# A change to a kernel

A Trainium2 kernel in Tile. Each change is traced through the code before it is run; then its result is given, and at the end why.

## The inputs

From the reference program:

~~~python
D_MODEL = 1024
BATCH = 1
SEQ = 1024
DEPTH = 1
GRID_W = 64
CTX_LEN = 256
MLSTM_HEADS = 4
MLSTM_DH = 128
MLSTM_W = MLSTM_HEADS * MLSTM_DH
MLSTM_CHUNK = 64
QK_CONV = 3
N_GATES = 4 * MLSTM_HEADS
ATTN_HEADS = 8
KV_HEADS = 2
ATTN_DH = 64
ATTN_W = ATTN_HEADS * ATTN_DH
KV_W = KV_HEADS * ATTN_DH
GQA_GROUP = ATTN_HEADS // KV_HEADS
WINDOW = 128
ATTN_BLOCK = 128
ROPE_BASE = 10000.0
ROPE_AXIS_PAIRS = ATTN_DH // 4
MIX_W = MLSTM_W + ATTN_W
IN_SPLITS = (2 * MLSTM_W, 3 * MLSTM_W, 4 * MLSTM_W, 4 * MLSTM_W + N_GATES,
             4 * MLSTM_W + N_GATES + ATTN_W, 4 * MLSTM_W + N_GATES + ATTN_W + KV_W)
IN_COLS = 4 * MLSTM_W + N_GATES + ATTN_W + 2 * KV_W
D_FF = 2816
FFN_CONV = 3
EPS = 1e-6
POOL_WINDOWS = (2, 4, 8, 16)
POOL_GROUP = D_MODEL // 8
POOL_WIDTH = len(POOL_WINDOWS) * POOL_GROUP
DIL_PAIRS = ((128, 1), (512, 4), (2048, 16))
DIL_HEADS_PER_GROUP = 4
DIL_HEADS = len(DIL_PAIRS) * DIL_HEADS_PER_GROUP
DIL_HEAD_DIM = 64
REL_BUCKETS = 32
def setup_inputs(seed=0):
    out = dict(first_inputs(seed))
    for name, value in second_inputs(seed + 1).items():
        if name != "x":
            out[name + "_2"] = value
    return out
def setup_inputs(seed=0):
    import zlib
    import numpy as np
    out = dict(_drawn_inputs(seed))
    spreads = {}
    factors = {'ctx': 2.746,
     'norm_mix': 8.0,
     'norm_ffn': 7.132,
     'qk_conv_b': 64.0,
     'mlstm_norm': 8.0,
     'attn_sink': 8.0,
     'ffn_conv_b': 8.0,
     'attn_norm_g_2': 4.157,
     'pool_scale_2': 6.547,
     's5_a_re_2': 64.0,
     's5_a_im_2': 28.352,
     's5_log_dt_2': 30.144,
     's5_b_re_2': 40.448,
     's5_b_im_2': 39.688,
     's5_c_re_2': 40.776,
     's5_c_im_2': 39.776,
     'ffn_norm_g_2': 13.094,
     'final_norm_g_2': 8.019,
     'rel_bias_2': 3.092}
    for name, (base, spread) in spreads.items():
        noise = np.random.default_rng([zlib.crc32(name.encode()), seed]).standard_normal(out[name].shape)
        drawn = base * np.exp(spread * noise) if base else spread * noise
        out[name] = jnp.asarray(drawn.astype(out[name].dtype))
    for name, factor in factors.items():
        out[name] = (out[name] * factor).astype(out[name].dtype)
    return out
~~~

## The kernel

This version passes the check below. Parts that the changes do not touch are left out, as marked.

~~~python
import math
from contextlib import ExitStack
import numpy as np
import concourse.bass as bass
import concourse.tile as tile
from concourse import mybir
F32 = mybir.dt.float32
F32R = mybir.dt.float32r
BF16 = mybir.dt.bfloat16
AF = mybir.ActivationFunctionType
ALU = mybir.AluOpType
AX = mybir.AxisListType
PSUM = bass.MemoryType.PSUM
DRAM = bass.MemoryType.DRAM
P = 128
D = 1024
T = 1024
HT = 512
KC = D // P
SLOT = 8 * 129
NCTX = 256
EPS = 1e-6
NEG = -1e30
TWO_PI_PARTS = (6.28125, float(np.float32(0.0019353071)) , 2 * math.pi - 6.28125 - float(np.float32(0.0019353071)))
LN2_PARTS = (0.693359375, -2.12194440e-4)
PIECES1 = (5, 5, 4, 4, 4)
def fm(w):
    k, m = w.shape
    return np.ascontiguousarray(
        w.reshape(k // P, P, m // P, P).transpose(2, 1, 0, 3).reshape(m // P, P, k)
    )
def cols(v):
    return np.ascontiguousarray(v.reshape(-1, P).T)
CONST_W = {}
def const_f32():
    parts = []
    idx = np.arange(P)
    ident = np.eye(P)
    parts.append(("ident", ident))
    parts.append(("nident", -ident))
    parts.append(("rev", ident[::-1]))
    parts.append(("triu", (idx[:, None] <= idx[None, :]) * 1.0))
    parts.append(("tril", (idx[:, None] >= idx[None, :]) * 1.0))
    q, c = idx[:, None], idx[None, :]
    z = np.zeros((P, P))
    prev = np.where(c >= q, 0.0, NEG)
    nxt = np.where(c <= q, 0.0, NEG)
    parts.append(("wmask", np.concatenate([z, z, prev, z, nxt], 1)))
    p = np.arange(P)
    d_, i_, h_ = p // 64, (p % 64) // 4, p % 4
    parts.append(("sel8", (d_ * 4 + h_)[:, None] == np.arange(8)[None, :]))
    parts.append(("oh16", i_[:, None] == np.arange(16)[None, :]))
    selt = np.zeros((P, P))
# ... lines 54 to 65 left out
CONST = const_f32()
# ... lines 67 to 75 left out
        ax, half, i = d // 32, (d % 32) // 16, d % 16
# ... lines 77 to 107 left out
def layout(i):
    A = {}
# ... lines 110 to 117 left out
    W = 512
# ... lines 119 to 133 left out
    A["small"] = np.ascontiguousarray(
        np.concatenate(
            [
                cols(i["norm_mix"][0]),
                cols(i["norm_ffn"][0]),
                cols(i["final_norm"]),
                cols(cw[0]),
                cols(cw[1]),
# ... lines 142 to 161 left out
    o1, o2, o3 = 512, 512 + 3 * 768, 512 + 3 * 768 + 1536
    A["w_sbqk"] = fm(w2[:, o2 : o2 + 1024])
    A["w_sbv"] = np.ascontiguousarray(w2[:, o2 + 1024 : o3].reshape(KC, P, 512))
    wd = w2[:, o1:o2].reshape(D, 3, 3, 256)
    A["w_dqk"] = np.concatenate([fm(wd[:, :2, g].reshape(D, 512)) for g in range(3)], 0)
# ... lines 167 to 197 left out
SM = {}
_o = 0
for _n, _w in (
    ("norm_mix", 8),
    ("norm_ffn", 8),
    ("final_norm", 8),
    ("cw0", 8),
    ("cw1", 8),
# ... lines 206 to 215 left out
class Kern:
    def __init__(self, ctx, tc, A, OUT, dbg):
        self.ctx, self.tc, self.nc, self.A, self.OUT, self.dbg = ctx, tc, tc.nc, A, OUT, dbg
        self.n = 0
        pool = lambda name, bufs, **k: ctx.enter_context(tc.tile_pool(name=name, bufs=bufs, **k))
        self.cp = pool("cp", 1)
        self.wp = pool("wp", 2)
        self.s4 = pool("s4", 31)
        self.sm = pool("sm", 3)
        self.mm = pool("mm", 2, space=PSUM)
        self.ax = pool("ax", 4, space=PSUM)
        self.dp = pool("dp", 1, space=DRAM)
    def nm(self, s):
        self.n += 1
        return f"{s}_{self.n}"
    def big(self, name="t", dt=F32):
        return self.slot(name, dt)[:, 0:T]
    def slot(self, name="t", dt=F32):
        return self.s4.tile([P, SLOT], dt, tag="s4", name=self.nm(name))
    def small(self, w, name="c", bufs=None):
        return self.sm.tile([P, w], F32, tag=f"sm{w}", name=self.nm(name), bufs=bufs or 4)
    def pmm(self):
        return self.mm.tile([P, T], F32, tag="mm", name=self.nm("mm"))
    def pax(self, w=512):
        return self.ax.tile([P, w], F32, tag="ax", name=self.nm("ax"))
    def c(self, name):
        o, w = CONST_W[name]
        return self.const[:, o : o + w]
    def smc(self, name, j):
        o, w = SM[name]
        return self.smalls[:, o + j : o + j + 1]
    def fill(self):
        if self.todo:
            b, m = self.todo.pop(0)
            self.gd[b, m] = self.spill("gd", self.gate(b, m))
    def setup(self):
        self.gd, self.todo = {}, [(b, m) for b in range(4) for m in range(KC)]
        nc, cp, A = self.nc, self.cp, self.A
# ... lines 254 to 256 left out
        self.const = cp.tile([P, CONST.shape[1]], F32, name="const")
        nc.sync.dma_start(self.const, A["const"])
        n = A["small"].shape[1]
        self.smalls = cp.tile([P, n], F32, name="smalls")
        nc.sync.dma_start(self.smalls, A["small"])
        self.ones = cp.tile([P, P], F32, name="ones")
        nc.vector.memset(self.ones, 1.0)
        self.identb = cp.tile([P, P], BF16, name="identb")
        nc.vector.tensor_copy(self.identb, self.c("ident"))
    def load_w(self, src, kw):
        nc = self.nc
        w = self.wp.tile([P, kw], F32, tag="w", name=self.nm("w"), bufs=3)
        nc.sync.dma_start(w, src)
        hi = self.wp.tile([P, kw], F32R, tag="wh", name=self.nm("wh"))
        lo = self.wp.tile([P, kw], F32R, tag="wl", name=self.nm("wl"))
        nc.scalar.activation(hi, w, AF.Copy)
        nc.vector.tensor_tensor(lo, w, hi.bitcast(F32), ALU.subtract)
        return hi, lo
    def gemm(self, hi, lo, targets, first=True, last=True, k0=0):
        nc = self.nc
        n = len(targets[0][1])
        for k in range(n):
            wh = hi[:, (k0 + k) * P : (k0 + k + 1) * P]
            wl = lo[:, (k0 + k) * P : (k0 + k + 1) * P]
            s = first and k == 0
            e = last and k == n - 1
            for ps, xh, xl in targets:
                nc.tensor.matmul(ps, lhsT=wh, rhs=xh[k], start=s, stop=False)
            for ps, xh, xl in targets:
                nc.tensor.matmul(ps, lhsT=wh, rhs=xl[k], start=False, stop=False)
            for ps, xh, xl in targets:
                nc.tensor.matmul(ps, lhsT=wl, rhs=xh[k], start=False, stop=e)
    def halves(self, ts):
        return [[t[:, h * HT : (h + 1) * HT] for t in ts] for h in range(2)]
    def xtargets(self, ps, xh, xl):
        return [(ps[:, h * HT : (h + 1) * HT], xh[h], xl[h]) for h in range(2)]
    def half_tiles(self, n, name, dt=F32R):
        out = []
        for k in range(0, n, 2):
            t = self.big(name, dt)
            out += [t[:, 0:HT], t[:, HT:T]]
        return out[:n]
    def split(self, src, hi, lo, scale=None):
        nc = self.nc
        if scale is None:
            nc.scalar.activation(hi, src, AF.Copy)
            nc.vector.tensor_tensor(lo, src, hi.bitcast(F32), ALU.subtract)
        else:
            nc.scalar.activation(hi, src, AF.Copy, scale=scale)
            nc.vector.scalar_tensor_tensor(lo, src, scale, hi.bitcast(F32), ALU.mult, ALU.subtract)
    def rsqrt(self, y, v, w):
        nc = self.nc
        I32 = mybir.dt.int32
        g = self.sm.tile([P, w], I32, tag=f"smi{w}", name=self.nm("rg"))
# ... lines 311 to 315 left out
        for _ in range(3):
            nc.vector.tensor_tensor(t, y, y, ALU.mult)
            nc.vector.tensor_tensor(t, t, hv, ALU.mult)
            nc.vector.scalar_tensor_tensor(y, t, 1.5, y, ALU.add, ALU.mult)
    def sumsq(self, acc, x, first, g=None, eng=None):
        nc = self.nc
        kw = {} if g is None else {"scale": g}
        if first:
            nc.scalar.activation(acc, x, AF.Square, **kw)
        else:
            sq = self.big("sq")[:, : x.shape[-1]]
            nc.scalar.activation(sq, x, AF.Square, **kw)
            (eng or nc.vector).tensor_tensor(acc, acc, sq, ALU.add)
    def colsum(self, acc):
        nc = self.nc
        nb = acc.shape[-1] // P
        ps = self.pax(2 * nb)
        for b in range(nb):
            nc.tensor.matmul(ps[:, 2 * b : 2 * b + 2], lhsT=acc[:, b * P : (b + 1) * P], rhs=self.ones[:, 0:2], start=True, stop=True)
        return ps[:, 0 : 2 * nb : 2]
    def bcast(self, out, y):
        nc = self.nc
        nb = out.shape[-1] // P
        ps = self.pax()
        for b in range(nb):
            nc.tensor.matmul(ps[:, b * P : (b + 1) * P], lhsT=y[:, b : b + 1].to_broadcast([P, P]), rhs=self.c("ident"), start=True, stop=True)
        nc.scalar.activation(out, ps[:, : nb * P], AF.Copy)
    def rstd(self, out, acc):
        nc = self.nc
        nb = acc.shape[-1] // P
        v, y = self.small(nb, "v"), self.small(nb, "y")
        nc.vector.tensor_scalar(v, self.colsum(acc), 1.0 / D, EPS, ALU.mult, ALU.add)
        self.rsqrt(y, v, nb)
        self.bcast(out, y)
    def rstd_twice(self, out1, out2, acc, accg):
        nc = self.nc
        nb = acc.shape[-1] // P
        v, r1, r2, w = (self.small(nb, n) for n in ("v", "r1", "r2", "w"))
        cg = self.colsum(accg)
        nc.vector.tensor_scalar(v, self.colsum(acc), 1.0 / D, EPS, ALU.mult, ALU.add)
        self.rsqrt(r1, v, nb)
        nc.vector.tensor_tensor(w, r1, r1, ALU.mult)
        nc.vector.tensor_tensor(w, cg, w, ALU.mult)
        nc.vector.tensor_scalar(w, w, 1.0 / D, EPS, ALU.mult, ALU.add)
        self.rsqrt(r2, w, nb)
        nc.vector.tensor_tensor(r2, r2, r1, ALU.mult)
        self.bcast(out2, r2)
        self.bcast(out1, r1)
    def norm_split(self, x, r, g, s, hi, lo, eng=None):
        nc = self.nc
        w = x.shape[-1]
        t = self.big("nt")[:, :w]
        if s is None:
            nc.vector.scalar_tensor_tensor(t, x, g, r, ALU.mult, ALU.mult)
        else:
            (eng or nc.vector).tensor_tensor(t, x, r, ALU.mult)
            nc.scalar.activation(t, t, AF.Identity, scale=g, bias=s)
        nc.scalar.activation(hi, t, AF.Copy)
        nc.vector.tensor_tensor(lo, t, hi.bitcast(F32), ALU.subtract)
    def dump(self, name, ap):
        if self.dbg and name in self.dbg:
            self.nc.sync.dma_start(self.dbg[name], ap)
    def ada_setup(self, pp, n):
        nc, A = self.nc, self.A
        t = pp.tile([P, D], F32, name="csil") if n == "c" else pp.tile([P, T], F32, tag="wtl", name=self.nm("csil"), bufs=4)
        nc.sync.dma_start(t, A[n][0].partition_broadcast(P))
        nc.scalar.activation(t, t, AF.Silu)
        return t
    def ada_cols(self, mt, c, out, pool=None):
        nc = self.nc
        b = self.badaT[:, mt : mt + 1]
        if pool:
            w, s = pool.tile([P, D], F32, tag="wtl", name=self.nm("wa"), bufs=4), self.small(1, "ac")
            nc.sync.dma_start(w, self.A["w_ada"][mt])
            nc.gpsimd.tensor_tensor(w, w, c, ALU.mult)
            nc.scalar.activation(w, w, AF.Copy, accum_out=s)
            nc.gpsimd.tensor_tensor(out[:, mt : mt + 1], s, b, ALU.add)
        else:
            w = self.wp.tile([P, D], F32, tag="w", name=self.nm("wa"), bufs=3)
            nc.sync.dma_start(w, self.A["w_ada"][mt])
            junk = self.sm.tile([P, D], BF16, tag="junk", name=self.nm("junk"), bufs=1)
            nc.vector.tensor_tensor_reduce(junk, w, c, 1.0, b, ALU.mult, ALU.add, out[:, mt : mt + 1])
    def block1_mix(self):
        nc, tc, A = self.nc, self.tc, self.A
        ex = ExitStack()
        ep = ex.enter_context(tc.tile_pool(name="b1", bufs=1))
        ex2 = ExitStack()
        pp = ex2.enter_context(tc.tile_pool(name="b1p", bufs=1))
        self.badaT = self.cp.tile([P, 48], F32, name="badaT")
        self.adaT = self.cp.tile([P, 48], F32, name="adaT")
        self.adaC = self.cp.tile([P, 16], F32, name="adaC")
        gmix = lambda t, k: nc.vector.tensor_tensor(t[:, 8 + k : 9 + k], t[:, 8 + k : 9 + k], self.smc("norm_mix", k), ALU.mult)
        csil = self.ada_setup(pp, "c")
        xs = [self.big("x") for _ in range(KC)]
        acc, rx = self.big("acc"), self.big("rx")
        halves = [slice(h * HT, (h + 1) * HT) for h in range(2)]
        load = lambda k, sl: nc.sync.dma_start(xs[k][:, sl], A["xT"][k * P : (k + 1) * P, sl])
        for k in range(KC):
            last = load(k, halves[0])
        after = ExitStack()
        after.enter_context(tc.issue_after(last.ins))
        self.setup()
        for h, sl in enumerate(halves):
# ... lines 419 to 445 left out
        def project(m, ch=None, cl=None):
            hi, lo = ready.pop(m, None) or self.load_w(A["w_fm1"][m], D)
            ps = self.pmm()
            tg = self.xtargets(ps, hh2, hl2)
            pc = None
            if ch:
                pc = self.pax()[:, :NCTX]
                tg.append((pc, ch, cl))
            self.gemm(hi, lo, tg)
            return ps, pc
        def rope(ps):
            s, r = self.big("ro"), self.big("rot")
            nc.vector.stream_shuffle(r, ps, mask=[(j + 16) % 32 for j in range(32)])
            nc.vector.tensor_tensor(s, ps, cos, ALU.mult)
            nc.vector.tensor_tensor(r, r, sin, ALU.mult)
            nc.vector.tensor_tensor(s, s, r, ALU.add)
            return s
        def silu_conv(y, ps, w, j):
            self.conv3(y, ps, w, "cw", "cb", j)
            nc.scalar.activation(y, y, AF.Silu)
# ... lines 466 to 498 left out
        kc0 = ep.tile([P, NCTX], F32, name="kc0")
        kc1 = ep.tile([P, NCTX], F32, name="kc1")
        nc.gpsimd.memset(kc0, 0.0)
        nc.gpsimd.memset(kc1, 0.0)
        ps, pc = project(16, ch, cl)
# ... lines 504 to 506 left out
        gb = ep.tile([P, 16], F32, name="gb")
        nc.sync.dma_start(gb, A["gate_b"][0].partition_broadcast(P))
        G = ep.tile([P, 2, 2, 16, 4], F32, name="G")
# ... lines 510 to 515 left out
        for c0, cw, per in ((384, 272, 3), (0, 384, 2)):
            wth, wtl = [], []
            for k0 in range(0, KC, per):
                nk = min(per, KC - k0)
                w = self.wp.tile([P, nk * cw], F32, tag="w", name=self.nm("wt"), bufs=3)
                nc.sync.dma_start(w.rearrange("p (k c) -> p k c", k=nk), A["w_tm"][k0 : k0 + nk, :, c0 : c0 + cw].rearrange("k p c -> p k c"))
                hi, lo = self.slot("wth", F32R)[:, : nk * cw], pp.tile([P, T], F32R, tag="wtl", name=self.nm("wtl"), bufs=4)[:, : nk * cw]
# ... lines 523 to 525 left out
            for b in range(10):
# ... lines 527 to 540 left out
                v = ep.tile([P, P], F32, tag="va", name=self.nm("va"), bufs=10)
# ... lines 542 to 553 left out
        for h in range(4):
            for m in (h, 4 + h):
# ... lines 556 to 560 left out
                if m < 4:
                    y = ep.tile([P, NCTX], F32, tag="kc", name=self.nm("kc"), bufs=4)
# ... lines 563 to 570 left out
        mp = ex.enter_context(tc.tile_pool(name="b1m", bufs=1))
# ... lines 572 to 577 left out
        xs = [self.big("x") for _ in range(KC)]
        def out(m, h):
            x = xs[m][:, h * HT : (h + 1) * HT]
            nc.sync.dma_start(x, A["xT"][m * P : (m + 1) * P, h * HT : (h + 1) * HT])
            hi, lo = self.load_w(A["w_out"][m], D)
            ps = self.pmm()[:, 0:HT]
            self.gemm(hi, lo, [(ps, yh[h], yl[h])])
            nc.vector.scalar_tensor_tensor(x, ps, self.adaT[:, 16 + m : 17 + m], x, ALU.mult, ALU.add)
        hh, hl = self.finish(xs, out, lambda k: (self.adaT[:, 32 + k : 33 + k], self.adaT[:, 24 + k : 25 + k]))
# ... lines 587 to 590 left out
    def finish(self, xs, out, gain):
        acc, r = self.big("acc"), self.big("r")
        hh, hl = [], []
        def norm(k, h):
            sl = slice(h * HT, (h + 1) * HT)
            g, s = gain(k)
            self.norm_split(xs[k][:, sl], r[:, sl], g, s, hh[h][k], hl[h][k])
        for h in range(2):
            sl = slice(h * HT, (h + 1) * HT)
            for m in range(KC):
                out(m, h)
                self.sumsq(acc[:, sl], xs[m][:, sl], m == 0)
                if h == 1:
                    norm(m, 0)
            hh.append(self.half_tiles(KC, "hh"))
            hl.append(self.half_tiles(KC, "hl"))
            self.rstd(r[:, sl], acc[:, sl])
        for k in range(KC):
            norm(k, 1)
# ... lines 610 to 626 left out
    def window(self, ep, qd, kd, kc0, kc1, va):
        nc, A = self.nc, self.A
        ID = self.c("ident")
# ... lines 630 to 639 left out
        sink = ep.tile([P, 8], F32, name="sink")
# ... lines 641 to 644 left out
        def scores(n, v):
            lo_, hi_ = span(n)
            nk = 2 + hi_ - lo_
            W = nk * P
# ... lines 649 to 651 left out
            for j in range(4):
                ps = self.pmm()
                nc.tensor.matmul(ps[:, 0:256], lhsT=q[j][:, tq], rhs=kc[v], start=True, stop=True)
                nc.tensor.matmul(ps[:, 256:512], lhsT=q[j][:, tq], rhs=kx[v][:, lo_ * P : (lo_ + 2) * P], start=True, stop=True)
                if nk == 5:
                    nc.tensor.matmul(ps[:, 512:640], lhsT=q[j][:, tq], rhs=kx[v][:, (lo_ + 2) * P : hi_ * P], start=True, stop=True)
                if (2 * n + v) % 2:
                    s = self.wp.tile([P, D], F32, tag=("w", "w", "wh", "wl")[j], name=self.nm("ws"), bufs=3 if j < 2 else 2)
                else:
                    s = ep.tile([P, 640], F32, tag="ws", name=self.nm("ws"), bufs=4)
# ... lines 662 to 674 left out
            for j in range(4):
                nc.scalar.activation(ss[j][:, :W], ss[j][:, :W], AF.Exp, scale=0.125, bias=nm[:, j : j + 1], accum_out=den[:, j : j + 1])
            nc.vector.tensor_tensor(den, den, es, ALU.add)
            nc.vector.reciprocal(den, den)
# ... lines 679 to 681 left out
        def values(n, v, ss):
# ... lines 683 to 686 left out
            for k in range(nk):
# ... lines 688 to 690 left out
                t = self.sm.tile([P, 512], F32, tag="it", name=self.nm("pt"), bufs=2)
                if k % 2:
                    nc.vector.tensor_copy(t, pt)
                else:
                    nc.scalar.activation(t, pt, AF.Copy)
                vb = va[k] if k < 2 else va[2 + lo_ + k - 2]
                nc.tensor.matmul(pv[hp, :], lhsT=vb[:, hp], rhs=t, start=k == 0, stop=k == nk - 1)
            for j in range(4):
                nc.scalar.activation(q[j][hp, n * P : (n + 1) * P], pv[hp, j * P : (j + 1) * P], AF.Copy)
        ss = scores(*units[0])
        for i, u in enumerate(units):
# ... lines 702 to 706 left out
    def gtile(self, fp, j):
        if j < 3:
            return fp.tile([P, T], F32R, tag="g", name=self.nm("g"), bufs=6)
        return self.big("g", F32R)
    def conv3(self, y, ps, w, wn, bn, j):
        nc = self.nc
        nc.scalar.activation(y[:, :w], ps[:, :w], AF.Identity, scale=self.smc(wn + "1", j), bias=self.smc(bn, j))
        nc.vector.scalar_tensor_tensor(y[:, 1:w], ps[:, 0 : w - 1], self.smc(wn + "0", j), y[:, 1:w], ALU.mult, ALU.add)
        nc.vector.scalar_tensor_tensor(y[:, 0 : w - 1], ps[:, 1:w], self.smc(wn + "2", j), y[:, 0 : w - 1], ALU.mult, ALU.add)
    def mlstm(self, ep, km, kc, qm, vx, so, G):
        nc = self.nc
        ID, ones = self.c("ident"), self.ones
        t128 = lambda n: ep.tile([P, P], F32, tag="t_" + n, name=self.nm(n))
# ... lines 720 to 733 left out
        R = self.pax(256)
# ... lines 735 to 757 left out
        M = t128("M")
# ... lines 759 to 767 left out
        nc.vector.tensor_tensor(emt, cums, q[:, 0:128], ALU.add)
        nc.scalar.activation(emt, emt, AF.Exp, scale=-1.0)
        nc.vector.tensor_copy(m0b, q[:, 128:256])
        nc.vector.tensor_tensor(wst, b, q[:, 256:384], ALU.subtract)
# ... lines 772 to 776 left out
        for n in ("mfwd", "mbwd"):
            mk = ep.tile([P, P], BF16, tag=n, name=self.nm(n))
# ... lines 779 to 785 left out
        for h in range(4):
# ... lines 787 to 795 left out
            for d in range(2):
                t = self.big("kw").rearrange("p (n e) -> p n e", n=8)
                tc_ = ep.tile([P, 2, P], F32, tag="kwc", name=self.nm("kwc"), bufs=2)
                kw.append([tc_[:, n, :] for n in range(2)] + [t[:, n, :] for n in range(8)])
            for g in range(3):
                nn = 4 if g < 2 else 2
                for d in range(2):
                    for n in range(g * 4, g * 4 + nn):
# ... lines 804 to 811 left out
                        else:
                            nc.scalar.activation(kw[d][n], src, AF.Copy, scale=wst[:, c : c + 1])
            yield
            st = []
            for d in range(2):
                S = self.slot("st").rearrange("p (n e) -> p n e", n=8)
                prev = None
                for i0 in range(0, 9, 3):
# ... lines 820 to 824 left out
                    for i in range(i0, i0 + 3):
                        o = (i - i0) * 129
                        c = col(d, i, h)
                        if i == 0:
                            dst = ep.tile([P, 129], F32, tag="st0", name=self.nm("st0"), bufs=2)
# ... lines 830 to 836 left out
            PT, QI = [], []
# ... lines 838 to 840 left out
            for half in range(2):
# ... lines 842 to 845 left out
                for d in range(2):
# ... lines 847 to 857 left out
                    it = self.sm.tile([P, 512], F32, tag="it", name=self.nm("it"), bufs=2)
                    dt = self.sm.tile([P, 512], F32, tag="dt", name=self.nm("dt"), bufs=2)
# ... lines 860 to 910 left out
            for half in range(2):
# ... lines 912 to 915 left out
                sl = slice(half * 512, half * 512 + 512)
                nc.vector.scalar_tensor_tensor(sg[:, sl], pt, self.smc("mlstm_norm", h), sg[:, sl], ALU.mult, ALU.mult)
            yield sg
    def block1_ffn(self, xs, hh, hl):
        nc, tc, A = self.nc, self.tc, self.A
        with tc.tile_pool(name="f1", bufs=1) as fp:
            tmp = lambda n: fp.tile([P, T], F32, tag="tmp", name=self.nm(n), bufs=2)
            cw = fp.tile([P, 4 * 22], F32, name="fcw")
            nc.sync.dma_start(cw, A["ffn_conv"])
            j0 = 0
            for pn in PIECES1:
                gh, gl = [], []
                for j in range(j0, j0 + pn):
                    hi, lo = self.load_w(A["w_up"][j], D)
                    pa = self.pmm()
                    self.gemm(hi, lo, self.xtargets(pa, hh, hl))
                    hi, lo = self.load_w(A["w_up"][22 + j], D)
                    pv = self.pmm()
                    self.gemm(hi, lo, self.xtargets(pv, hh, hl))
                    y = tmp("y")
                    c = lambda i: cw[:, i * 22 + j : i * 22 + j + 1]
                    nc.scalar.activation(y, pa, AF.Identity, scale=c(1), bias=c(3))
                    nc.vector.scalar_tensor_tensor(y[:, 1:T], pa[:, 0 : T - 1], c(0), y[:, 1:T], ALU.mult, ALU.add)
                    nc.vector.scalar_tensor_tensor(y[:, 0 : T - 1], pa[:, 1:T], c(2), y[:, 0 : T - 1], ALU.mult, ALU.add)
                    nc.scalar.activation(y, y, AF.Gelu_apprx_tanh)
                    nc.vector.tensor_tensor(y, y, pv, ALU.mult)
                    hi, lo = self.gtile(fp, j - j0), self.gtile(fp, j - j0)
                    self.split(y, hi, lo)
                    gh.append(hi)
                    gl.append(lo)
                gh, gl = self.halves(gh), self.halves(gl)
                if j0 + pn == 22:
                    break
                for m in range(KC):
                    hi, lo = self.load_w(A["w_down"][m, :, j0 * P : (j0 + pn) * P], pn * P)
                    ps = self.pmm()
                    self.gemm(hi, lo, self.xtargets(ps, gh, gl))
                    nc.vector.scalar_tensor_tensor(xs[m], ps, self.adaT[:, 40 + m : 41 + m], xs[m], ALU.mult, ALU.add)
                j0 += pn
            def out(m, h):
                hi, lo = self.load_w(A["w_down"][m, :, j0 * P : 22 * P], pn * P)
                ps = self.pmm()[:, 0:HT]
                self.gemm(hi, lo, [(ps, gh[h], gl[h])])
                x = xs[m][:, h * HT : (h + 1) * HT]
                nc.vector.scalar_tensor_tensor(x, ps, self.adaT[:, 40 + m : 41 + m], x, ALU.mult, ALU.add)
            self.block2_norm(xs, out)
    def block2_norm(self, xs, out):
        nc, A = self.nc, self.A
        gg = self.cp.tile([P, 8], F32, name="gg")
        nc.vector.tensor_tensor(gg, self.smalls[:, SM["final_norm"][0] : SM["final_norm"][0] + 8], self.smalls[:, SM["attn_norm"][0] : SM["attn_norm"][0] + 8], ALU.mult)
        acc, accg, r1, r2 = (self.big(n) for n in ("acc", "accg", "r1", "r2"))
        self.xh = [self.big("xh", F32R) for _ in range(KC)]
        self.xl = [self.big("xl", F32R) for _ in range(KC)]
        self.xd = [self.dp.tile([P, T], F32, name=self.nm("xd"), tag=f"xd{k}") for k in range(KC)]
        def norm(k, h):
            sl = slice(h * HT, (h + 1) * HT)
            self.norm_split(xs[k][:, sl], r2[:, sl], gg[:, k : k + 1], None, self.xh[k][:, sl], self.xl[k][:, sl])
        for h in range(2):
            sl = slice(h * HT, (h + 1) * HT)
            for m in range(KC):
                out(m, h)
                self.sumsq(acc[:, sl], xs[m][:, sl], m == 0)
                self.sumsq(accg[:, sl], xs[m][:, sl], m == 0, g=self.smc("final_norm", m))
                if h == 1:
                    norm(m, 0)
            self.rstd_twice(r1[:, sl], r2[:, sl], acc[:, sl], accg[:, sl])
        for k in range(KC):
            norm(k, 1)
        self.xh2, self.xl2 = self.halves(self.xh), self.halves(self.xl)
        for k in range(KC):
            self.dump(f"x2{k}", xs[k])
            nc.vector.scalar_tensor_tensor(xs[k], xs[k], self.smc("final_norm", k), r1, ALU.mult, ALU.mult)
            nc.sync.dma_start(self.xd[k], xs[k])
            self.dump(f"xb{k}", xs[k])
            if self.dbg and "xn0" in self.dbg:
                self.dump(f"xn{k}", self.xh[k].bitcast(F32))
    def tm_weights(self, src, cw):
        nc = self.nc
        wh, wl = [], []
        per = T // cw
        for k0 in range(0, KC, per):
            w = self.wp.tile([P, T], F32, tag="w", name=self.nm("wt"), bufs=3)
            nc.sync.dma_start(w.rearrange("p (k c) -> p k c", k=per), src[k0 : k0 + per].rearrange("k p c -> p k c"))
            hi, lo = self.big("wth", F32R), self.big("wtl", F32R)
            self.split(w, hi, lo)
            wh += [hi[:, j * cw : (j + 1) * cw] for j in range(per)]
            wl += [lo[:, j * cw : (j + 1) * cw] for j in range(per)]
        return wh, wl
    def tm_gemm(self, ps, tok, wh, wl):
        nc = self.nc
        for k in range(KC):
            a, b = tok(self.xh[k]), tok(self.xl[k])
            nc.tensor.matmul(ps, lhsT=a, rhs=wh[k], start=k == 0, stop=False)
            nc.tensor.matmul(ps, lhsT=a, rhs=wl[k], start=False, stop=False)
            nc.tensor.matmul(ps, lhsT=b, rhs=wh[k], start=False, stop=k == KC - 1)
    def spill(self, name, t):
        d = self.dp.tile([P, T], F32, name=self.nm(name), tag=self.nm(name))
        self.nc.sync.dma_start(d, t)
        return d
    def stick(self):
        nc, tc, A = self.nc, self.tc, self.A
        out = []
        with tc.tile_pool(name="sb", bufs=1) as fp:
            half = lambda n, b=2: fp.tile([P, 512], F32, tag=n, name=self.nm(n), bufs=b)
            ntril, nones = fp.tile([P, P], F32, name="ntril"), fp.tile([P, P], F32, name="nones")
            nc.vector.tensor_scalar(ntril, self.c("tril"), -1.0, None, ALU.mult)
            nc.vector.memset(nones, -1.0)
            m01 = fp.tile([P, P], F32, name="m01")
            nc.vector.tensor_tensor(m01, self.ones, self.c("tril"), ALU.subtract)
            mneg = fp.tile([P, P], BF16, name="mneg")
            nc.vector.tensor_scalar(mneg, self.c("tril"), NEG, None, ALU.mult)
            wh, wl = self.tm_weights(A["w_sbv"], 512)
            vs = []
            for b in range(8):
                if b % 2 == 0:
                    vt = self.big("vs")
                ps = self.pax()
                self.tm_gemm(ps, lambda x: x[:, b * P : (b + 1) * P], wh, wl)
                v = vt[:, (b % 2) * 512 : (b % 2 + 1) * 512]
                nc.scalar.activation(v, ps, AF.Copy)
                vs.append(v)
            qk = []
            for h in range(4):
                r = []
                for m in (h, 4 + h):
                    hi, lo = self.load_w(A["w_sbqk"][m], D)
                    ps = self.pmm()
                    self.gemm(hi, lo, self.xtargets(ps, self.xh2, self.xl2))
                    t = self.big("sqk")
                    if m < 4:
                        last = nc.scalar.activation(t, ps, AF.Copy, scale=128 ** -0.5)
                    else:
                        nc.vector.tensor_copy(t, ps)
                    r.append(t)
                qk.append(r)
            with tc.issue_after(last.ins):
                pre = nc.scalar.preload_act_table_set("natural_log_exp_and_others")
            for h in range(4):
                q, k = qk[h]
                o = self.big("osb")
                for Q in range(2):
                    po = self.pax()
                    S = half("S")
                    nc.gpsimd.memset(S, 0.0)
                    kb1 = Q * 4 + 3
                    for kb in range(kb1, -1, -1):
                        q0 = max(kb * P, Q * 512)
                        c0 = q0 - Q * 512
                        N = 512 - c0
                        diag = kb >= Q * 4
                        z = self.pax()
                        zz = z[:, :N]
                        nc.tensor.matmul(zz, lhsT=k[:, kb * P : (kb + 1) * P], rhs=q[:, q0 : q0 + N], start=True, stop=False, skip_group_check=True)
                        t, L = half("t"), half("L")
                        with tc.issue_after(pre.ins):
                            nc.scalar.activation(t[:, :N], zz, AF.Abs)
                        nc.scalar.activation(t[:, :N], t[:, :N], AF.Exp, scale=-1.0)
                        nc.scalar.activation(t[:, :N], t[:, :N], AF.Ln, bias=1.0)
                        nc.vector.scalar_tensor_tensor(L[:, :N], zz, 0.0, t[:, :N], ALU.max, ALU.add)
                        if diag:
                            nc.vector.tensor_tensor(L[:, :P], L[:, :P], m01, ALU.mult)
                            nc.tensor.matmul(z[:, :P], lhsT=self.identb, rhs=mneg, start=False, stop=False, skip_group_check=True)
                        nc.tensor.matmul(zz, lhsT=ntril, rhs=L[:, :N], start=False, stop=kb == kb1, skip_group_check=True)
# ... lines 1079 to 1083 left out
                        nc.scalar.activation(w[:, :N], zz, AF.Exp)
                        nc.tensor.matmul(po[:, c0:512], lhsT=vs[kb][:, h * P : (h + 1) * P], rhs=w[:, :N], start=kb == kb1, stop=kb == 0, skip_group_check=True)
                    nc.vector.tensor_copy(o[:, Q * 512 : (Q + 1) * 512], po)
                self.dump(f"ysb{h}", o)
# ... lines 1088 to 1090 left out
    def dilated(self):
        nc, tc, A = self.nc, self.tc, self.A
        ID = self.c("ident")
        out = []
        with tc.tile_pool(name="dl", bufs=1) as fp:
            tab = fp.tile([32, 12], F32, name="tab")
            nc.sync.dma_start(tab, A["rel_bias"])
            seld = fp.tile([32, 264], F32, name="seld")
            nc.sync.dma_start(seld, A["dil_sel"])
            mst = fp.tile([P, 3, 2, 4, 8], F32, name="mst")
            ED = self.dp.tile([12, 384], F32, name=self.nm("ED"), tag="ED")
            SD = self.dp.tile([3, 2, 32, P], F32, name=self.nm("SD"), tag="SD")
            num, stat = [], []
            for g, dil in enumerate((1, 4, 8)):
                oh = fp.tile([32, 384], F32, tag="oh", name=self.nm("oh"))
                ng = fp.tile([4, 384], F32, tag="ng", name=self.nm("ng"))
# ... lines 1107 to 1113 left out
                for h in range(4):
                    hk = fp.tile([P, 256], F32, tag="hk", name=self.nm("hk"), bufs=2)
# ... lines 1116 to 1119 left out
                    t = fp.tile([P, 256], F32, tag="bias", name=self.nm("bias"), bufs=4)
# ... lines 1121 to 1126 left out
                else:
                    nat = lambda x, n: x[:, n:T:8]
                wh, wl = self.tm_weights(A["w_dv"][g], 256)
                vs = []
                for b in range(8):
                    if b % 4 == 0:
                        vt = self.big("vd")
                    ps = self.pax(256)
                    self.tm_gemm(ps, lambda x: nat(x, b), wh, wl)
                    v = vt[:, (b % 4) * 256 : (b % 4 + 1) * 256]
                    nc.scalar.activation(v, ps, AF.Copy)
                    vs.append(v)
                q, k = [], []
                for m in range(4):
                    hi, lo = self.load_w(A["w_dqk"][4 * g + m], D)
                    ps = self.pmm()
                    self.gemm(hi, lo, self.xtargets(ps, self.xh2, self.xl2))
                    pv = ps.rearrange("p (l s) -> p l s", s=dil)
                    if m < 2:
                        t = self.big("dq")
                        nc.scalar.activation(t.rearrange("p (s l) -> p l s", s=dil), pv, AF.Copy, scale=0.125)
                        q.append(t)
                    else:
                        kk = []
                        for r in range(2):
# ... lines 1152 to 1154 left out
                            if r:
                                nc.scalar.activation(t.rearrange("p (s l) -> p l s", s=dil)[sl], pv[sl], AF.Copy)
                            else:
                                nc.vector.tensor_copy(t.rearrange("p (s l) -> p l s", s=dil)[sl], pv[sl])
# ... lines 1159 to 1161 left out
                for n in range(8):
                    prev = n > 0 if g == 0 else (n % 2 == 1 if g == 1 else False)
                    k0, c0 = ((n - 1) * P, 0) if prev else (n * P, P)
                    W = 256 - c0
                    sl = slice(n * P, (n + 1) * P)
                    s4 = fp.tile([P, 4, 256], F32, tag="ds", name=self.nm("ds"), bufs=2)
# ... lines 1168 to 1183 left out
                    for c in range(c0, 256, P):
# ... lines 1185 to 1187 left out
                        t = self.sm.tile([P, 512], F32, tag="it" if c else "dt", name=self.nm("dpt"), bufs=2)
                        if c:
                            nc.scalar.activation(t, pp, AF.Copy)
                        else:
                            nc.vector.tensor_copy(t, pp)
                        pt.append(t)
                    pv = self.pax(256)
                    for h in range(4):
                        o = pv[64 * (h % 2) : 64 * (h % 2) + 64, (h // 2) * P : (h // 2 + 1) * P]
                        for i, t in enumerate(pt):
                            vb = vs[n - len(pt) + 1 + i]
                            nc.tensor.matmul(o, lhsT=vb[:, 64 * h : 64 * h + 64], rhs=t[:, h * P : (h + 1) * P], start=i == 0, stop=i == len(pt) - 1)
                    for j in range(2):
                        if j:
                            nc.scalar.activation(nat(nt[j], n), pv[:, P : 2 * P], AF.Copy)
                        else:
                            nc.vector.tensor_copy(nat(nt[j], n), pv[:, 0:P])
# ... lines 1205 to 1210 left out
                st = fp.tile([32, 256], F32, tag="st", name=self.nm("st"), bufs=3)
                if g == 0:
                    nc.vector.tensor_copy(st, pt[0:32, :])
                else:
                    s0 = fp.tile([32, 256], F32, tag="st0", name=self.nm("st0"), bufs=1)
# ... lines 1216 to 1225 left out
            t32 = lambda n: fp.tile([32, P], F32, tag="c_" + n, name=self.nm(n))
            M = t32("M")
# ... lines 1228 to 1242 left out
            for g in range(3):
                nc.vector.tensor_tensor(es[g], es[g], den, ALU.mult)
                E = self.big("E")[0:32, :]
# ... lines 1246 to 1249 left out
            for j in range(2):
                y = None
                for g in range(3):
                    ps = self.pmm()
                    for c in range(2):
                        nc.tensor.matmul(ps[:, c * 512 : (c + 1) * 512], lhsT=seld[:, j * P : (j + 1) * P], rhs=ex[g][:, c * 512 : (c + 1) * 512], start=True, stop=True)
# ... lines 1256 to 1262 left out
    def s5(self):
        nc, tc, A = self.nc, self.tc, self.A
        ID = self.c("ident")
        V, G = nc.vector, nc.gpsimd
        out = []
        with tc.tile_pool(name="s5", bufs=1) as fp:
            t32 = lambda n: fp.tile([P, 32], F32, tag="p_" + n, name=self.nm(n))
            pa = fp.tile([P, 65], F32, name="pa")
            nc.sync.dma_start(pa, A["s5_a"])
            are, aim, sgn = pa[:, 0:32], pa[:, 32:64], pa[:, 64:65]
            swp = fp.tile([P, P], F32, name="swp")
# ... lines 1274 to 1281 left out
            for c in LN2_PARTS:
                V.scalar_tensor_tensor(dt, k, -c, dt, ALU.mult, ALU.add)
            nc.scalar.activation(t, dt, AF.Tanh, scale=0.5)
            V.tensor_scalar(u, t, -1.0, 1.0, ALU.mult, ALU.add)
            V.reciprocal(u, u)
            V.scalar_tensor_tensor(dt, t, 1.0, u, ALU.add, ALU.mult)
            ki = fp.tile([P, 32], mybir.dt.int32, name="ki")
# ... lines 1289 to 1298 left out
            sh, ch = t32("sh"), t32("ch")
            nc.scalar.activation(sh, be, AF.Sin, scale=0.5)
            V.scalar_tensor_tensor(t, be, -1.0, be, ALU.mult, ALU.max)
            V.tensor_scalar(t, t, -0.5, math.pi / 2, ALU.mult, ALU.add)
# ... lines 1303 to 1310 left out
            V.scalar_tensor_tensor(xn, al, -1.0, al, ALU.mult, ALU.min)
            nc.scalar.activation(t, xn, AF.Tanh, scale=0.5)
            V.tensor_scalar(u, t, -1.0, 1.0, ALU.mult, ALU.add)
            V.reciprocal(u, u)
# ... lines 1315 to 1347 left out
            pw = lambda n: fp.tile([P, 32, 9], F32, name=n)
# ... lines 1349 to 1372 left out
            B = self.slot("B")[:, 0:1024].rearrange("p (v g c) -> p v g c", v=2, g=32)
            C = self.slot("C")[:, 0:1024].rearrange("p (v g c) -> p v g c", v=2, g=32)
# ... lines 1375 to 1385 left out
            X = [self.big("X").rearrange("p (g k c) -> p g k c", g=8, k=8) for _ in range(4)]
            wh, wl = self.tm_weights(A["w_s5"], 512)
            for tau in range(8):
                ps = self.pax()
                self.tm_gemm(ps, lambda x: x[:, tau:T:8], wh, wl)
                for q in range(4):
                    nc.scalar.activation(X[q][:, :, tau, :], ps[:, q * P : (q + 1) * P].rearrange("p (g c) -> p g c", g=8), AF.Copy)
            db = self.big("db")[:, 0:512]
            nc.sync.dma_start(db, A["s5_d"][0].partition_broadcast(P))
            KD = self.dp.tile([32, 16, 240], F32, name=self.nm("KD"), tag="KD")
# ... lines 1396 to 1400 left out
            for q in range(4):
                gs = slice(8 * q, 8 * q + 8)
                v8 = lambda x: x.rearrange("p (g c) -> p g c", g=8)
                CL = fp.tile([P, 8, 9, 16], F32, tag="CL", name=self.nm("CL"))
                CT = fp.tile([P, 8, 9, 16], F32, tag="CT", name=self.nm("CT"))
# ... lines 1406 to 1411 left out
                ksb = fp.tile([16, 8, P], F32, tag="ksb", name=self.nm("ksb"))
                for j in range(2):
                    pk = self.pax()
                    for g in range(4):
                        nc.tensor.matmul(pk[0:16, g * P : (g + 1) * P], lhsT=Bb[:, 0, 8 * q + 4 * j + g, :], rhs=CLf[:, 4 * j + g, 0:P], start=True, stop=True)
                    nc.scalar.activation(ksb[:, 4 * j : 4 * j + 4, :].rearrange("p g k -> p (g k)"), pk[0:16, :], AF.Copy)
                nc.sync.dma_start(KD[gs, :, 112:240].rearrange("g c k -> c g k"), ksb)
                TP = v8(self.big("TP"))
# ... lines 1420 to 1423 left out
                BL = self.big("BL").rearrange("p (g k c) -> p g k c", g=8, k=8)
                BT = self.big("BT").rearrange("p (g k c) -> p g k c", g=8, k=8)
# ... lines 1426 to 1431 left out
                RT = v8(self.big("RT"))
                U = v8(self.big("U"))
                for j in range(2):
                    pr, pu = self.pax(), self.pax()
                    for g in range(4):
                        nc.tensor.transpose(pr[:, g * P : (g + 1) * P], BL[:, 4 * j + g].rearrange("p k c -> p (k c)"), ID)
                        nc.tensor.transpose(pu[:, g * P : (g + 1) * P], X[q][:, 4 * j + g].rearrange("p k c -> p (k c)"), ID)
                    nc.scalar.activation(RT[:, 4 * j : 4 * j + 4], pr.rearrange("p (g c) -> p g c", g=4), AF.Copy)
                    V.tensor_copy(U[:, 4 * j : 4 * j + 4], pu.rearrange("p (g c) -> p g c", g=4))
                Ec, Es = v8(self.big("Ec")), v8(self.big("Es"))
                pc, pss, t8 = (fp.tile([P, 8, 1], F32, tag="ph" + n, name=self.nm("ph")) for n in "cst")
# ... lines 1443 to 1467 left out
                for j in range(2):
                    j4 = slice(4 * j, 4 * j + 4)
                    p1, p2 = self.pax(), self.pax()
                    for g in range(4):
                        o = slice(g * P, (g + 1) * P)
                        R = RT[:, 4 * j + g, :]
# ... lines 1474 to 1479 left out
                S = v8(self.big("S"))
# ... lines 1481 to 1483 left out
                H = rt
# ... lines 1485 to 1494 left out
                Y = self.big("Y").rearrange("p (g k c) -> p g k c", g=8, k=8)
# ... lines 1496 to 1535 left out
    def pool(self):
        nc, tc, A = self.nc, self.tc, self.A
        out = []
        with tc.tile_pool(name="po", bufs=1) as fp:
            rec = fp.tile([P, 16], F32, name="rec")
            nc.sync.dma_start(rec, A["pool_rec"])
            wp = fp.tile([P, 4, P], F32, name="pw")
# ... lines 1543 to 1569 left out
    def gate(self, b, m):
        hi, lo = self.load_w(self.A["w_gate"][b, m], D)
        pg = self.pmm()
        self.gemm(hi, lo, self.xtargets(pg, self.xh2, self.xl2))
        g = self.big("g")
        self.nc.scalar.activation(g, pg, AF.Tanh, scale=0.5)
        return g
    def merge(self, ys, gd):
        nc, tc, A = self.nc, self.tc, self.A
        ex = ExitStack()
        fp = ex.enter_context(tc.tile_pool(name="mg", bufs=8))
        mg = []
        for b in range(4):
# ... lines 1583 to 1592 left out
            for m in range(KC):
# ... lines 1594 to 1601 left out
                if b == 0:
                    t = fp.tile([P, T], F32, tag="mg", name=self.nm("mg"))
# ... lines 1604 to 1615 left out
        xs = [self.big("x") for _ in range(KC)]
        def proj(m, h):
            x = xs[m][:, h * HT : (h + 1) * HT]
            nc.sync.dma_start(x, self.xd[m][:, h * HT : (h + 1) * HT])
            hi, lo = self.load_w(A["w_out2"][m], D)
            ps = self.pmm()[:, 0:HT]
            self.gemm(hi, lo, [(ps, mh[h], ml[h])])
            nc.vector.tensor_tensor(x, ps, x, ALU.add)
# ... lines 1624 to 1627 left out
    def block2_ffn(self, xs, hh, hl):
        nc, tc, A = self.nc, self.tc, self.A
        with tc.tile_pool(name="f2", bufs=1) as fp:
            j0 = 0
            for pn in PIECES1:
                gh, gl = [], []
                for j in range(j0, j0 + pn):
# ... lines 1635 to 1640 left out
                    y = fp.tile([P, T], F32, tag="tmp", name=self.nm("y"), bufs=2)
# ... lines 1642 to 1657 left out
            def norm(k, sl):
                x = xs[k][:, sl]
                nc.vector.scalar_tensor_tensor(x, x, self.smc("final_norm_2", k), r[:, sl], ALU.mult, ALU.mult)
                nc.sync.dma_start(self.OUT["outT"][k * P : (k + 1) * P, sl], x)
# ... lines 1662 to 1676 left out
def build(nc, tc, A, OUT, dbg=None):
    with ExitStack() as ctx:
        K = Kern(ctx, tc, A, OUT, dbg)
        K.block1_ffn(*K.block1_mix())
        ys = {}
        ys[2] = K.stick()
        ys[1] = K.dilated()
        ys[3] = K.s5()
        ys[0] = K.pool()
        gd = K.gd
        K.block2_ffn(*K.merge(ys, gd))
def kernel(**inputs):
# ... lines 1689 to 1692 left out
    A, maps = {}, {}
    for n, a in arrays.items():
        maps[f"in_{n}_dram"] = a
        A[n] = nc.dram_tensor(f"in_{n}_dram", a.shape, mybir.dt.from_np(a.dtype), kind="ExternalInput").ap()
    out = nc.dram_tensor("out_0_dram", (D, T), F32, kind="ExternalOutput").ap()
# ... lines 1698 to 1702 left out
~~~

## The check

Each version is built for the chip and then run in the instruction-level simulator with its race detector on. The run must end, and the outputs must be finite and agree with the reference within bounds. A version can fail by a data race, a semaphore race, a deadlock, NaN or inf, wrong values, a read of memory that it has not written, or a refusal by the build. The simulator fills memory that was never written with NaN and refuses most reads of bytes that still belong to an earlier tile. Tile gives a tile its slot at its first write; tiles of one tag take their slots in the order in which the code first writes them, while other ready work may be reordered; a deadlock over slots is found when the kernel is built. The race detector takes semaphore waits and drains, with what follows from them, as order. Queue order serves between TensorE's matmuls and transposes, except in the row-tile case below; on another engine it does not order a compute instruction's write after an earlier compute instruction's read, whatever the distance. It also counts as data races, when nothing orders them, two engines on one PSUM bank and 32-partition quadrant, reads included; two matmuls from different row tiles of one tiling mode into one bank and quadrant; and two Pool instructions in which different Q7 cores both read or both write the same 16 partitions, the cores being counted from each operand's start partition. A wait on an engine's compute instruction covers its earlier compute instructions. Most reads of SBUF or PSUM bytes last written under another tensor's name are refused, padding included.

## Change 1, to the kernel above

~~~diff
--- before.py
+++ after.py
@@ -23,7 +23,7 @@
 NEG = -1e30
 TWO_PI_PARTS = (6.28125, float(np.float32(0.0019353071)) , 2 * math.pi - 6.28125 - float(np.float32(0.0019353071)))
 LN2_PARTS = (0.693359375, -2.12194440e-4)
-PIECES1 = (5, 5, 4, 4, 4)
+PIECES1 = (4, 4, 4, 5, 5)
 def fm(w):
     k, m = w.shape
     return np.ascontiguousarray(
@@ -963,22 +963,23 @@
         nc, A = self.nc, self.A
         gg = self.cp.tile([P, 8], F32, name="gg")
         nc.vector.tensor_tensor(gg, self.smalls[:, SM["final_norm"][0] : SM["final_norm"][0] + 8], self.smalls[:, SM["attn_norm"][0] : SM["attn_norm"][0] + 8], ALU.mult)
-        acc, accg, r1, r2 = (self.big(n) for n in ("acc", "accg", "r1", "r2"))
         self.xh = [self.big("xh", F32R) for _ in range(KC)]
         self.xl = [self.big("xl", F32R) for _ in range(KC)]
         self.xd = [self.dp.tile([P, T], F32, name=self.nm("xd"), tag=f"xd{k}") for k in range(KC)]
+        r1, r2 = self.big("r1"), self.big("r2")
         def norm(k, h):
             sl = slice(h * HT, (h + 1) * HT)
             self.norm_split(xs[k][:, sl], r2[:, sl], gg[:, k : k + 1], None, self.xh[k][:, sl], self.xl[k][:, sl])
         for h in range(2):
             sl = slice(h * HT, (h + 1) * HT)
+            acc = self.big("acc")
             for m in range(KC):
                 out(m, h)
-                self.sumsq(acc[:, sl], xs[m][:, sl], m == 0)
-                self.sumsq(accg[:, sl], xs[m][:, sl], m == 0, g=self.smc("final_norm", m))
+                self.sumsq(acc[:, 0:HT], xs[m][:, sl], m == 0)
+                self.sumsq(acc[:, HT:T], xs[m][:, sl], m == 0, g=self.smc("final_norm", m))
                 if h == 1:
                     norm(m, 0)
-            self.rstd_twice(r1[:, sl], r2[:, sl], acc[:, sl], accg[:, sl])
+            self.rstd_twice(r1[:, sl], r2[:, sl], acc[:, 0:HT], acc[:, HT:T])
         for k in range(KC):
             norm(k, 1)
         self.xh2, self.xl2 = self.halves(self.xh), self.halves(self.xl)
@@ -1024,16 +1025,6 @@
             nc.vector.tensor_tensor(m01, self.ones, self.c("tril"), ALU.subtract)
             mneg = fp.tile([P, P], BF16, name="mneg")
             nc.vector.tensor_scalar(mneg, self.c("tril"), NEG, None, ALU.mult)
-            wh, wl = self.tm_weights(A["w_sbv"], 512)
-            vs = []
-            for b in range(8):
-                if b % 2 == 0:
-                    vt = self.big("vs")
-                ps = self.pax()
-                self.tm_gemm(ps, lambda x: x[:, b * P : (b + 1) * P], wh, wl)
-                v = vt[:, (b % 2) * 512 : (b % 2 + 1) * 512]
-                nc.scalar.activation(v, ps, AF.Copy)
-                vs.append(v)
             qk = []
             for h in range(4):
                 r = []
@@ -1048,6 +1039,16 @@
                         nc.vector.tensor_copy(t, ps)
                     r.append(t)
                 qk.append(r)
+            wh, wl = self.tm_weights(A["w_sbv"], 512)
+            vs = []
+            for b in range(8):
+                if b % 2 == 0:
+                    vt = self.big("vs")
+                ps = self.pax()
+                self.tm_gemm(ps, lambda x: x[:, b * P : (b + 1) * P], wh, wl)
+                v = vt[:, (b % 2) * 512 : (b % 2 + 1) * 512]
+                nc.scalar.activation(v, ps, AF.Copy)
+                vs.append(v)
             with tc.issue_after(last.ins):
                 pre = nc.scalar.preload_act_table_set("natural_log_exp_and_others")
             for h in range(4):
~~~

### Trace

1. The diff, in order.
   - `PIECES1` becomes (4, 4, 4, 5, 5). It touches `j0`, `w_down` column ranges, and the `g` and `s4` tiles made by `gtile`.
   - `block2_norm` drops `accg`. One `acc` tile per half holds the plain sum in 0:512 and the gained sum in 512:1024. All are tag `s4`, as are `r1` and `r2`.
   - `stick` moves the `w_sbv` weights and the `vs` block from before the `qk` loop to after it. Tags touched are `s4`, `w`, `ax`.

2. Pieces: do they still cover 22 blocks? `j0` runs 0, 4, 8, 12, 17. At 17, `j0 + pn == 22` breaks, and `out` loads columns 17*128 to 22*128, which is 5*128 = `pn * P`. Each index j is covered once. `layout` and `block2_ffn` are partly left out, so any further use of `PIECES1` there is not judged.

3. Slots during the up-projection: `xs` holds 8. `half_tiles(KC, ...)` makes 4 tiles, called four times, so `hh` and `hl` hold 16. With pn = 5, j - j0 = 3 and 4 send hi and lo to `big`, adding 4. The sum is 28 of 31, the same peak that the first piece of the old order had.

4. Does `block2_norm` overflow now that the last piece keeps 4 `s4` tiles instead of 2? The `hh`/`hl` tiles end with the last up-projection.
   - h = 0: `xs` 8, g 4, `acc` 1, `sq` 1, then `r2`, `r1`.
   - h = 1, m = 0: 8 + 4 + 2 + the new `acc` 1 = 15, plus `sq`, `nt`, `xh[0]`, `xl[0]`.
   - h = 1, m = 7: before `norm(7, 0)` the `xh`/`xl` tiles number 14, so 8 + 4 + 2 + 1 + 14 = 29, with `sq` 30 and `nt` 31.
   - `xh[7]` and `xl[7]` come after the matmuls of `out(7, 1)`, the last readers of the g tiles. Those matmuls need no later `s4` slot, so 4 slots return. This closes.

5. Are the sums right? At m = 0, `first` writes both halves of `acc` by `AF.Square`, and later trips add `sq` at width 512. `rstd_twice(..., acc[:, 0:HT], acc[:, HT:T])` gets nb = 4 for each, as before. Every column that `colsum` reads was written under this `acc`. The second half uses a new tile, so the first `acc` is not overwritten early.

6. `stick`, `last` and `pre`: `last` is the scalar copy for h = 3, m = 3, set before `with tc.issue_after(last.ins)`. The preload may come before the `vs` copies. By the Trainium skill's ScalarE page, copy sits in every table set, so `AF.Copy` keeps its table.

7. `stick`, tile lifetimes in the old order. `self.xh` and `self.xl` hold 16 and stay live, since `dilated`, `s5` and `gate` read them. `tm_weights(..., 512)` has `per = T // cw` = 2, hence four trips with `hi` and `lo`: 8 slots. `vs` takes 4. That gives 28. The weights end at b = 7, then q and k take 8: 16 + 4 + 8 = 28. An `osb` and a gate tile still fit.

8. The new order, with `xs` already freed by the spill to `xd`. Each h makes two `self.big("sqk")`, so after h = 3 there are 8, total 24. The weight trips then go 26, 28, 30. Trip 4, k0 = 6, writes `hi` as the 31st tile, and `lo` asks for a 32nd. `pool("s4", 31)` has no such slot.

9. Can any of the 31 be released first?
   - Weights: `tm_gemm` at b = 0 walks k = 0..7 and needs wl[6], in the missing tile. Trips b = 1..7 read wh[0] again, so none of the seven is finished.
   - `xh`/`xl`: read by the same `tm_gemm` and by later mixers.
   - `sqk`: read by `nc.tensor.matmul(zz, lhsT=k[...], rhs=q[...])`.

10. Could the scores run early and free q and k? `z = self.pax()` has tag `ax`, with 4 slots, and follows the eight `ps = self.pax()` of the `vs` block. First writes of a tag keep code order, and the fifth `ps` needs the first one copied out, which needs the finished b = 0 sum, thus the missing weights. In addition `po` reads `vs[kb]`. The cycle is closed: `lo` waits for a slot, every slot waits for a reader, and those readers wait for `lo`. The four `vs` tiles would raise demand further, to 36.

11. The partly unseen lines of `stick` (1079 to 1083, 1088 to 1090) stand after the first `z` matmul in code and do not shrink these holdings. PSUM for `qk` is `mm` alone, evacuated each trip, with nothing added.

12. Weighing: the pieces and `acc` hunks close. The move in `stick` needs 32 simultaneous `s4` tiles out of 31 on every schedule, before a race or value could matter. The forecast is a slot deadlock found when the kernel is built.

Verdict before the run: it deadlocks (chance of passing: 3 in 100).

### Result

The version deadlocked.

~~~text
DeadlockException: Deadlock detected!
Tile S_1852_11235 (needed by I-11236, InstMemset from kernel.py::1060) is waiting for a slot of tag 'S' of pool 'sb' (bufs=2); all of that tag's slots are held by S_1797_11044, S_1815_11110.
Tile ax_1790_10936 (needed by I-10937, InstMatmult from kernel.py::1009) is waiting for a slot of tag 'ax' of pool 'ax' (bufs=4); all of that tag's slots are held by ax_1784_10830, ax_1785_10856, ax_1787_10883, ax_1788_10909.
Tile wtl_1782_10826 (needed by I-10828, InstTensorTensor from kernel.py::303) is waiting for a slot of tag 's4' of pool 's4' (bufs=31); all of that tag's slots are held by sqk_1735_10404, sqk_1740_10461, sqk_1745_10518, sqk_1750_10575, sqk_1755_10632, sqk_1760_10689, sqk_1765_10746, sqk_1770_10803, wth_1772_10807, wth_1775_10813, wth_1778_10819, wth_1781_10825, wtl_1773_10808, wtl_1776_10814, wtl_1779_10820, xh_1567_9651, xh_1568_9652, xh_1569_9653, xh_1570_9654, xh_1571_9655, xh_1572_9656, xh_1573_9657, xh_1574_9658, xl_1575_9659, xl_1576_9660, xl_1577_9661, xl_1578_9662, xl_1579_9663, xl_158 [cut]
Tile w_2048_12071 (needed by I-12072, InstDMACopy from kernel.py::269) is waiting for a slot of tag 'w' of pool 'wp' (bufs=3); all of that tag's slots are held by wt_1780_10823, wt_2032_11849, wt_2035_11855.
If the tiles on a line above must be live at the same time, raise bufs= for their tag or give some of them another tag.
  line 1699, in kernel: with tile.TileContext(nc) as tc:
~~~

## Trying a fix

Steps 8 to 10 found it: `wtl_1782_10826` is the 32nd `s4` tile behind eight `sqk`, four `wth`, three `wtl` and the `xh`/`xl` tiles (list cut). The `ax`, `S` and `w` lines wait behind it. Loading one head's weights at a time keeps the moved order.

~~~diff
--- before.py
+++ after.py
@@ -1040,14 +1040,13 @@
                     r.append(t)
                 qk.append(r)
-            wh, wl = self.tm_weights(A["w_sbv"], 512)
             vs = []
-            for b in range(8):
-                if b % 2 == 0:
-                    vt = self.big("vs")
-                ps = self.pax()
-                self.tm_gemm(ps, lambda x: x[:, b * P : (b + 1) * P], wh, wl)
-                v = vt[:, (b % 2) * 512 : (b % 2 + 1) * 512]
-                nc.scalar.activation(v, ps, AF.Copy)
-                vs.append(v)
+            for h in range(4):
+                wh, wl = self.tm_weights(A["w_sbv"][:, :, h * P : (h + 1) * P], P)
+                vt = self.big("vs")
+                for b in range(8):
+                    ps = self.pax(P)
+                    self.tm_gemm(ps, lambda x: x[:, b * P : (b + 1) * P], wh, wl)
+                    nc.scalar.activation(vt[:, b * P : (b + 1) * P], ps, AF.Copy)
+                vs.append(vt)
             with tc.issue_after(last.ins):
                 pre = nc.scalar.preload_act_table_set("natural_log_exp_and_others")
@@ -1084,5 +1083,5 @@
                         w = half("w")
                         nc.scalar.activation(w[:, :N], zz, AF.Exp)
-                        nc.tensor.matmul(po[:, c0:512], lhsT=vs[kb][:, h * P : (h + 1) * P], rhs=w[:, :N], start=kb == kb1, stop=kb == 0, skip_group_check=True)
+                        nc.tensor.matmul(po[:, c0:512], lhsT=vs[h][:, kb * P : (kb + 1) * P], rhs=w[:, :N], start=kb == kb1, stop=kb == 0, skip_group_check=True)
                     nc.vector.tensor_copy(o[:, Q * 512 : (Q + 1) * 512], po)
                 self.dump(f"ysb{h}", o)
~~~

With `cw` = 128, `per` is 8, so a head needs one `hi` and one `lo`. The peak is 16 + 8 + 2 + 4 = 30 of 31 `s4` slots, and no pool grows. Each product sums the same terms in the same order. The risks are the 128-column F32R matmuls, the sliced weight access pattern, and a left-out line that still indexes `vs` by block. These weigh little against a closed slot count. Chance of passing: 87 in 100.

The patched version passed the check.

The run shows that the version now fits in the 31 slots, as the count of 30 forecast, that the left-out lines do not index `vs` by block, and that 128-column F32R products stay within the bounds; the patched version was not run on a chip. The patch cures the fault with the moved order intact. It gives up 512-column products: 768 value matmuls replace 192. Moving the `vs` block back before the `qk` loop would also mend it.

## Why change 1 failed

The deciding rule comes from the check's text and the message: a tag has `bufs` slots, a slot comes back only after the last use of its tile, and first writes of the tag keep code order. Before the change the same lines were protected because `vs` was built first: the eight weight tiles could be released before q and k were complete, and up to there no point in `stick` needed more than 28 slots.

On a chip. The build stops while the instructions are being ordered, so no program exists and nothing reaches a chip.

The trace in hindsight. The forecast was right. Steps 8 to 10 decided it, and the message confirms them. One detail of step 4 is false: it adds `sq` at h = 1, m = 0, but there `first` is true and `sumsq` makes no `sq` tile, so only `nt`, `xh[0]` and `xl[0]` come on top of the 15. The slip only overcounts and changes nothing. The other totals, 28 in steps 3 and 7, 31 at m = 7 in step 4 and 36 in step 10, hold. The sizes of pieces and the shared `acc` stay in the patched version, which passed, and that settles the doubts of steps 2 to 5 in the simulator. Step 11 touched left-out lines but only bounded them. No second fault showed.

To carry over. When a block that builds long-lived tiles moves across another that draws on the same tag, add up all tiles live at the point where the later block needs its full set, and ask of each holder whether its last reader can run before the tile that waits.
